# A change to a kernel

A Trainium2 kernel in Tile for eight cores. Each change is traced through the code before it is run; then its result is given, and at the end why.

## The inputs

From the reference program:

~~~python
D_MODEL = 1024
BATCH = 1
SEQ = 512
DEPTH = 1
GRID_W = 64
CTX_LEN = 256
HEAD_DIM = 64
ROPE_THETA = 10000.0
NORM_EPS = 1e-6
Q_BLOCK = 128
DIFF_HEADS = 4
DIFF_V_DIM = 2 * HEAD_DIM
DIFF_WIDTH = DIFF_HEADS * DIFF_V_DIM
GQA_Q_HEADS = 8
GQA_KV_HEADS = 2
GQA_GROUP = GQA_Q_HEADS // GQA_KV_HEADS
GQA_WIDTH = GQA_Q_HEADS * HEAD_DIM
MIX_WIDTH = DIFF_WIDTH + GQA_WIDTH
GQA_KV_WIDTH = GQA_KV_HEADS * HEAD_DIM
IN_COLS = 3 * DIFF_WIDTH + GQA_WIDTH + 2 * GQA_KV_WIDTH
_IN_SPLITS = (DIFF_WIDTH, 2 * DIFF_WIDTH, 3 * DIFF_WIDTH,
              3 * DIFF_WIDTH + GQA_WIDTH, 3 * DIFF_WIDTH + GQA_WIDTH + GQA_KV_WIDTH)
PEER_HEADS = 8
PEER_N_KEYS = 128
PEER_N_EXPERTS = PEER_N_KEYS * PEER_N_KEYS
PEER_QUERY_DIM = 256
PEER_HALF = PEER_QUERY_DIM // 2
PEER_TOPK = 16
PEER_CHUNK = 128
kernel_name = "hymba_diffattn_gqa_peer_dit"
_drawn_inputs = setup_float32
def setup_float32(seed: int = 0) -> dict:
    key = jax.random.key(0)
    ks = jax.random.split(key, 24)
    D = D_MODEL
    nrm = lambda k, shape, s: jax.random.normal(k, shape, jnp.float32) * s
    return {
        "x": nrm(ks[0], (BATCH, SEQ, D), 1.0),
        "c": nrm(ks[1], (BATCH, D), 1.0),
        "ctx": nrm(ks[2], (BATCH, CTX_LEN, D), 1.0),
        "c_ctx": nrm(ks[3], (D,), 1.0),
        "w_mod": nrm(ks[4], (DEPTH, D, 6 * D), 0.5 * D ** -0.5),
        "b_mod": nrm(ks[5], (DEPTH, 6 * D), 0.01),
        "norm1_g": 1.0 + nrm(ks[6], (DEPTH, D), 0.02),
        "norm2_g": 1.0 + nrm(ks[7], (DEPTH, D), 0.02),
        "w_in": nrm(ks[8], (DEPTH, D, IN_COLS), D ** -0.5),
        "w_out": nrm(ks[9], (DEPTH, MIX_WIDTH, D), MIX_WIDTH ** -0.5),
        "diff_lq1": nrm(ks[10], (DEPTH, HEAD_DIM), 0.1),
        "diff_lk1": nrm(ks[11], (DEPTH, HEAD_DIM), 0.1),
        "diff_lq2": nrm(ks[12], (DEPTH, HEAD_DIM), 0.1),
        "diff_lk2": nrm(ks[13], (DEPTH, HEAD_DIM), 0.1),
        "diff_subln_g": 1.0 + nrm(ks[14], (DEPTH, DIFF_V_DIM), 0.02),
        "gqa_q_norm_g": 1.0 + nrm(ks[15], (DEPTH, HEAD_DIM), 0.02),
        "gqa_k_norm_g": 1.0 + nrm(ks[16], (DEPTH, HEAD_DIM), 0.02),
        "peer_wq": nrm(ks[17], (DEPTH, D, PEER_HEADS * PEER_QUERY_DIM), D ** -0.5),
        "peer_subkeys": nrm(ks[18], (DEPTH, PEER_HEADS, 2, PEER_N_KEYS, PEER_HALF), PEER_HALF ** -0.5),
        "peer_u": nrm(ks[19], (DEPTH, PEER_N_EXPERTS, D), D ** -0.5),
        "peer_v": nrm(ks[20], (DEPTH, PEER_N_EXPERTS, D), (PEER_HEADS * PEER_TOPK) ** -0.5),
        "final_norm_g": 1.0 + nrm(ks[21], (D,), 0.02),
    }
def setup_float32(seed=0):
    import zlib
    import numpy as np
    out = dict(_drawn_inputs(seed))
    spreads = {}
    factors = {'b_mod': 5.908,
     'norm1_g': 8.0,
     'norm2_g': 8.0,
     'diff_lq1': 8.0,
     'diff_lq2': 4.989,
     'diff_subln_g': 8.0,
     'gqa_q_norm_g': 8.0,
     'gqa_k_norm_g': 8.0,
     'peer_wq': 3.715,
     'peer_subkeys': 3.704,
     'peer_u': 4.157,
     'peer_v': 3.704,
     'final_norm_g': 2.743}
    for name, (base, spread) in spreads.items():
        noise = np.random.default_rng([zlib.crc32(name.encode()), seed]).standard_normal(out[name].shape)
        drawn = base * np.exp(spread * noise) if base else spread * noise
        out[name] = __import__('jax').numpy.asarray(drawn.astype(out[name].dtype))
    for name, factor in factors.items():
        out[name] = (out[name] * factor).astype(out[name].dtype)
    return out
def setup_inputs():
    return {k: jnp.asarray(v).astype(jnp.bfloat16) for k, v in setup_float32(0).items()}
~~~

## The kernel

This version passes the check below. Parts that the changes do not touch are left out, as marked.

~~~python
import contextlib
import math
import ml_dtypes
import numpy as np
import concourse.bass as bass
from concourse import mybir
BF = mybir.dt.bfloat16
F16 = mybir.dt.float16
F32 = mybir.dt.float32
U32 = mybir.dt.uint32
I32 = mybir.dt.int32
AF = mybir.ActivationFunctionType
OP = mybir.AluOpType
AX = mybir.AxisListType
EPS = 1e-6
LIMIT = 172032
KEEP = ("x1T", "h2", "gfr", "qT", "wq")
def input_shard_spec():
    eight = ("core_a", "core_b", "hbm")
    return {
        "peer_wq": (None, None, eight),
        "peer_subkeys": (None, eight, None, None, None),
        "peer_u": (None, eight, None),
        "peer_v": (None, eight, None),
    }
# ... lines 26 to 29 left out
    rows, cols = n // 64, n % 64
# ... lines 31 to 41 left out
def kernel(tc, ins, outs):
    nc = tc.nc
    V, S, P, T, SY = nc.vector, nc.scalar, nc.gpsimd, nc.tensor, nc.sync
# ... lines 45 to 55 left out
    iota = np.tile(np.arange(128, dtype=np.float32), (128, 1))
    iota16 = np.tile(np.repeat(np.arange(16, dtype=np.float32), 16), (128, 1))
# ... lines 58 to 62 left out
    with contextlib.ExitStack() as st:
        cp = st.enter_context(tc.sbuf_pool(name="cp", bufs=1))
        fx = st.enter_context(tc.sbuf_pool(name="fx", bufs=1))
        wk = st.enter_context(tc.sbuf_pool(name="wk", bufs=2))
        ps = st.enter_context(tc.psum_pool(name="ps", bufs=1))
        def bank(shape, dt, name, tag="b"):
            return ps.tile(shape, dt, name=name, tag=tag, bufs=2)
        def bank2(name):
            return ps.tile([128, 1024], F32, name=name, tag="s2", bufs=2)
        held, freed = [], []
        def big(shape, dt, name):
            size = -(-int(np.prod(shape[1:])) * mybir.dt.size(dt) // 32) * 32
            if size <= 600 or name in KEEP:
                return fx.tile(shape, dt, name=name)
            spots = {0, LIMIT - size} | {b for _, b, _ in held} | {a - size for a, _, _ in held if a >= size}
            spots |= {e for pair in freed for e in pair}
            best = None
            for lo in spots:
                hi = lo + size
                if hi > LIMIT or any(a < hi and lo < b for a, b, _ in held):
                    continue
                age = max([n + 1 for n, (a, b) in enumerate(freed) if a < hi and lo < b], default=0)
                key = (age, lo if size > 2100 else -lo, lo)
                if best is None or key < best:
                    best = key
            assert best is not None, (name, size, sorted(held))
            lo = best[2]
            held.append((lo, lo + size, name))
            return cp.tile(shape, dt, name=name, offset=lo)
        def done(*names):
            for n in names:
                for h in [x for x in held if x[2] == n]:
                    held.remove(h)
                    freed.append(h[:2])
        mod1 = big([128, 8, 4], F32, "mod1")
        mod2 = big([128, 8, 4], F32, "mod2")
        oR = big([128, 768], F16, "oR")
        hT = big([128, 8, 512], F16, "hT")
        cr = [big([128, 3, 16], BF, f"cr{q}") for q in range(4)]
        Gr = [big([128, 8, 256], BF, f"Gr{q}") for q in range(4)]
        pr = [[big([128, 512], BF, f"pr{q}{h}") for h in range(2)] for q in range(4)]
        yr = [big([128, 1024], BF, f"yr{q}") for q in range(4)]
        shared = [mod1[:], mod2[:], oR[:], hT[:]] + [t[:] for t in cr + Gr + sum(pr, []) + yr]
        cc = st.enter_context(tc.collective(replica_groups=[list(range(8))], shared_outs=shared, sems=24))
        sem = list(cc.sems)
        def send(dst, src, i, **kw):
            inc = cc.remote_dma_broadcast_einops(dst, src, remote_sem=sem[i], **kw)
            cc.wait_inc(sem[i], inc, acquire=[dst])
        ms = tc.manual_schedule()
        ms.__enter__()
        S.preload_act_table_set("natural_log_exp_and_others")
        pid = SY.partition_id()
        rows = big([81, 128], BF, "rows")
        S.dma_start(out=rows[0:8, :], in_=ins["c"][0].rearrange("(k p) -> k p", p=128))
        S.dma_start(out=rows[8:16, :], in_=ins["c_ctx"][:].rearrange("(k p) -> k p", p=128))
        bcst_t = big([128, 1536], BF, "bcst_t")
        SY.dma_start(out=bcst_t[:, 0:128], in_=bcst_d[:, 0:128])
# ... lines 120 to 123 left out
        for i in range(2):
            SY.dma_start(out=xn[1 + i][:], in_=ins["x"][0].rearrange("(q p) d -> p q d", p=128)[:, 2 * i : 2 * i + 2, :])
        SY.dma_start(out=rows[16:64, :], in_=ins["b_mod"][0].rearrange("(k p) -> k p", p=128))
        SY.dma_start(out=rows[64:72, :], in_=ins["norm1_g"][0].rearrange("(k p) -> k p", p=128))
        idb = bcst_t[:, 0:128]
        iofx = bcst_t[:, 128:384].rearrange("p (a k) -> p a k", a=16)
        rselb = bcst_t[:, 384:1408].rearrange("p (g f) -> p g f", g=8)
# ... lines 131 to 134 left out
        QL = big([128, 4, 2, 128], F16, "QL")
        P.memset(QL[:], 0.0)
        def rsqrt_mean(dst, src, n):
            S.activation(dst, src, AF.Ln, scale=1.0 / n, bias=epst[: dst.shape[0], :])
            S.activation(dst, dst, AF.Exp, scale=-0.5)
        rp = bank([128, 16], BF, "rp")
        T.transpose(rp[:], rows[0:16, :], idb[0:16, 0:16])
        cols = big([128, 81], F32, "cols")
# ... lines 143 to 148 left out
        CV = big([128, 8, 2, 2], F16, "CV")
# ... lines 150 to 168 left out
        idh = big([128, 128], F16, "idh")
# ... lines 170 to 200 left out
        idf = cst_t[:, 0:128]
# ... lines 202 to 207 left out
        def sq(q):
            junk = wk.tile([128, 1024], BF, name="junk", bufs=1)
            S.activation(junk[:], xn[q // 2][:, q % 2, :], AF.Square, accum_out=ss[:, q : q + 1])
        def xtrans(q, copy=V.tensor_copy):
            xp = bank([128, 8, 128], BF, "xp", tag="u")
            for k in range(8):
                T.transpose(xp[:, k, :], xn[q // 2][:, q % 2, k * 128 : (k + 1) * 128], idb)
            copy(xT[:, :, q * 128 : (q + 1) * 128], xp[:])
# ... lines 216 to 225 left out
        A = big([128, 8, 2], F32, "A")
        AH = big([128, 8, 2], F32, "AH")
        AL = big([128, 8, 2], F32, "AL")
        B = big([128, 8, 2], F32, "B")
        SH = big([128, 8, 2, 2], F16, "SH")
# ... lines 231 to 240 left out
        FH = [big([128, 8, 128], F16, f"FH{i}") for i in range(3)]
        FL = [big([128, 8, 128], F16, f"FL{i}") for i in range(3)]
        FV = [big([128, 8, 192], F16, f"FV{i}") for i in range(2)]
        def fold(i, c0, w, late=False):
            for k in range(8):
                V.tensor_scalar_mul(FH[i][:, k, :], wi[:, k, c0 : c0 + 128], AH[:, k, w : w + 1])
            for k in range(0, 8, 2):
                V.tensor_scalar_mul(FL[i][:, k, :], wi[:, k, c0 : c0 + 128], AL[:, k, w : w + 1])
            if not late:
                fold_odd(i, c0, w)
        def fold_odd(i, c0, w):
            for k in range(1, 8, 2):
                S.activation(FL[i][:, k, :], wi[:, k, c0 : c0 + 128], AF.Copy, scale=AL[:, k, w : w + 1])
# ... lines 254 to 262 left out
        def shift(c0, c1):
            for k in range(8):
                T.matmul(shp[:, c0:c1], lhsT=SH[:, k, :, :].rearrange("p w h -> p (w h)"), rhs=wi[:, k, c0:c1], start=(k == 0), stop=(k == 7))
            S.copy(shw[:, 0, c0:c1], shp[:, c0:c1])
            V.tensor_sub(shw[:, 1, c0:c1], shp[:, c0:c1], shw[:, 0, c0:c1])
        def spread(dst, parts):
            for w, c0, c1, o in parts:
                for a in range(2):
                    T.matmul(dst[:, o : o + c1 - c0], lhsT=selt[:, w * 128 : (w + 1) * 128], rhs=shw[:, a, c0:c1], start=(a == 0), stop=(a == 1))
        CT = big([128, 2, 4, 2, 64], F32, "CT")
        ST = big([128, 2, 4, 2, 64], F32, "ST")
# ... lines 274 to 287 left out
        for w in range(2):
            P.tensor_mul(FV[w][:], wi[:, :, 256:448], A[:, :, w].unsqueeze(2).to_broadcast([128, 8, 192]))
        done("xn0", "xn1", "xn2", "rope")
        Y = big([128, 2, 4, 2, 64], F32, "Y")
        Yc = big([128, 2, 2, 64], F32, "Yc")
        VV = big([128, 6, 192], F16, "VV")
        ssg = big([128, 10], F32, "ssg")
        rsg = big([128, 10], F32, "rsg")
        Z = big([128, 2, 4, 2, 64], F32, "Z")
        t2 = big([128, 2, 4, 2, 64], F32, "t2")
        sqc = big([128, 2, 64], F32, "sqc")
        QH = big([128, 4, 2, 2, 64], F16, "QH")
        KN = big([128, 6, 2, 2, 64], F16, "KN")
        KT = [big([128, 768], F16, f"KT{hd}") for hd in range(2)]
        QHT = [big([128, 2, 512], F16, f"QT{hd}") for hd in range(2)]
        PK, PQ, PV = [None] * 2, [None] * 2, [None] * 3
        def project(dst, q, parts):
            for n_, W_ in enumerate(parts):
                for k in range(8):
                    T.matmul(dst, lhsT=xT[:, k, q * 128 : (q + 1) * 128], rhs=W_[:, k, :],
                             start=(n_ == 0 and k == 0), stop=(n_ == len(parts) - 1 and k == 7))
        fh = lambda t: t.rearrange("p h d -> p (h d)")
        def split_k(sl, Zk):
            S.copy(KN[:, sl, :, 0, :], Zk)
            V.tensor_sub(KN[:, sl, :, 1, :], Zk, KN[:, sl, :, 0, :])
        def trans_k(lo, n, copy):
            kp = bank([128, 2, n * 128], F16, "kp", tag="u")
            for hd in range(2):
                for j in range(n):
                    T.transpose(kp[:, hd, j * 128 : (j + 1) * 128], KN[:, lo + j, hd, :, :].rearrange("p a d -> p (a d)"), idh[:])
            for hd in range(2):
                copy(KT[hd][:, lo * 128 : (lo + n) * 128], kp[:, hd, :])
        def split_q(sl):
            zf = Z[:, 0, sl, :, :].rearrange("p q h d -> p (q h) d")
            qh = QH[:, sl, :, :, :].rearrange("p q h a d -> p (q h) a d")
            S.copy(qh, zf.unsqueeze(2).to_broadcast([128, zf.shape[1], 2, 64]))
            V.tensor_sub(QL[:, sl, :, 0:64], Z[:, 0, sl, :, :], QH[:, sl, :, 0, :])
        def trans_q(a):
            for hd in range(2):
                qp = bank([128, 2, 256], F16, "qp", tag="u")
                for j in range(2):
                    T.transpose(qp[:, 0, j * 128 : (j + 1) * 128], QH[:, 2 * a + j, hd, :, :].rearrange("p a d -> p (a d)"), idh[:])
                    T.transpose(qp[:, 1, j * 128 : (j + 1) * 128], QL[:, 2 * a + j, hd, :], idh[:])
                (S.copy if hd == 0 else V.tensor_copy)(QHT[hd][:, :, a * 256 : (a + 1) * 256], qp[:])
        def rope_views(g, j):
            sl = slice(2 * j, 2 * j + 2)
            f = lambda t: t[:, g, sl, :, :].rearrange("p q h d -> p (q h d)")
            hv = lambda t: f(t).rearrange("p (a h i) -> p a h i", h=2, i=16)
            return sl, f, hv
        def rope_swap(g, j, o, eng=V):
            sl, f, hv = rope_views(g, j)
            sqx = wk.tile([128, 2, 64], F32, name="sqx", bufs=2)
            S.activation(sqx[:], Y[:, g, sl, 1, :], AF.Square)
            eng.tensor_mul(hv(t2)[:, :, 0, :], hv(Y)[:, :, 1, :], hv(ST)[:, :, 0, :])
            V.tensor_mul(hv(t2)[:, :, 1, :], hv(Y)[:, :, 0, :], hv(ST)[:, :, 1, :])
            V.tensor_reduce(ssg[:, o : o + 2], sqx[:], axis=AX.X, op=OP.add)
        def rope_sum(g, j):
            sl, f, hv = rope_views(g, j)
            V.tensor_mul(f(Z), f(Y), f(CT))
            V.tensor_add(f(Z), f(Z), f(t2))
        def rope_norm(g, j, o):
            Zg = Z[:, g, 2 * j : 2 * j + 2, 1, :]
            V.tensor_mul(Zg, Zg, rsg[:, o : o + 2].unsqueeze(2).to_broadcast([128, 2, 64]))
        def rs_norm(o, n):
            rsqrt_mean(rsg[:, o : o + n], ssg[:, o : o + n], 64)
        def evac(g, j):
            src, off = (PK[j], shb_k[:, 0, :]) if g else (PQ[j], shb_v[:, 0:128])
            (PK if g else PQ)[j] = None
            for i in range(2):
                q = 2 * j + i
                V.scalar_tensor_tensor(fh(Y[:, g, q, :, :]), src[:, i * 128 : (i + 1) * 128], rs[:, 2 + q : 3 + q], off, op0=OP.mult, op1=OP.add)
        def project_v(t):
            if PV[t // 2] is None:
                PV[t // 2] = bank([128, 384], F32, "pv", tag="s2" if t // 2 == 2 else "b")
            project(PV[t // 2][:, (t % 2) * 192 : (t % 2 + 1) * 192], t, (FV[1 if t < 2 else 0],))
        def evac_v(t):
            o = 320 if t < 2 else 128
            V.scalar_tensor_tensor(VV[:, t, :], PV[t // 2][:, (t % 2) * 192 : (t % 2 + 1) * 192], rs[:, t : t + 1],
                                   shb_v[:, o : o + 192], op0=OP.mult, op1=OP.add)
            if t % 2:
                PV[t // 2] = None
        def mod2_part(mps2, j):
            for k in range(8):
                for h in range(2):
                    T.matmul(mps2[:, j : j + 1], lhsT=wm2[:, k, j * 128 : (j + 1) * 128], rhs=CV[:, k, h, 0:1],
                             start=(k == 0 and h == 0), stop=(k == 7 and h == 1))
        shift(0, 128)
        PKc = bank([128, 256], F32, "pkc", tag="s2")
        for q in range(2):
            project(PKc[:, q * 128 : (q + 1) * 128], q, (FH[1], FL[1]))
        PK[0] = bank([128, 256], F32, "pk0", tag="s2")
        project(PK[0][:, 0:128], 2, (FH[0], FL[0]))
        sk = bank([128, 256], F32, "sk")
# ... lines 381 to 401 left out
        spread(sv, ((0, 128, 448, 0), (1, 256, 448, 320)))
        rope_sum(1, 0)
        rope_norm(1, 0, 4)
        for j in range(2):
            V.scalar_tensor_tensor(Yc[:, j, 1, :], Yc[:, j, 1, :], rsg[:, 6 + j : 7 + j], gkf[:, 0, 1, :], op0=OP.mult, op1=OP.mult)
        evac(1, 1)
        split_k(slice(0, 2), Yc[:])
        split_k(slice(2, 4), Z[:, 1, 0:2, :, :])
        rope_swap(1, 1, 8)
        rs_norm(8, 2)
        S.copy(shb_v[:], sv[:])
        del sv, sk
        rope_sum(1, 1)
        PQ[0] = bank([128, 256], F32, "pq0", tag="u")
        for q in range(2):
            project(PQ[0][:, q * 128 : (q + 1) * 128], 2 + q, (FH[2], FL[2]))
        rope_norm(1, 1, 8)
        split_k(slice(4, 6), Z[:, 1, 2:4, :, :])
        evac(0, 0)
        rope_swap(0, 0, 0)
        rs_norm(0, 2)
        trans_k(0, 4, V.tensor_copy)
        PQ[1] = bank([128, 256], F32, "pq1", tag="s2")
        for q in range(2):
            project(PQ[1][:, q * 128 : (q + 1) * 128], 4 + q, (FH[2], FL[2]))
        trans_k(4, 2, S.copy)
        for t in (4, 5, 0, 1):
            project_v(t)
        rope_sum(0, 0)
        rope_norm(0, 0, 0)
        split_q(slice(0, 2))
        for t in (4, 5):
            evac_v(t)
        trans_q(0)
        evac(0, 1)
        done("FH0", "FH1", "FH2", "FL0", "FL1", "FL2")
        osb = big([128, 4, 192], F16, "osb")
        pts = [big([128, 768], F16, f"pt{i}") for i in range(4)]
        pTs = [big([128, 768], F16, f"pT{i}") for i in range(3)]
        st_ = {}
        def score(u):
            hd, q = u % 2, u // 2
            sp = bank2("sp")
            for a in range(2):
                lq = QHT[hd][:, a, q * 128 : (q + 1) * 128]
                T.matmul(sp[:, 0:512], lhsT=lq, rhs=KT[hd][:, 0:512], start=(a == 0), stop=(a == 1))
                T.matmul(sp[:, 512:768], lhsT=lq, rhs=KT[hd][:, 512:768], start=(a == 0), stop=(a == 1))
            nm = wk.tile([128, 1], F32, name="nm", bufs=4)
            V.tensor_reduce(nm[:], sp[:, 0:768], axis=AX.X, op=OP.max, negate=True)
            sm = wk.tile([128, 1], F32, name="sm", bufs=4)
            S.activation(pts[u % 4][:], sp[:, 0:768], AF.Exp, bias=nm[:], accum_out=sm[:])
            st_[u] = sm
        def ptrans(u):
            pt, pT = pts[u % 4], pTs[u % 3]
            pp = bank([128, 768], F16, "pp", tag="u")
            for kt in range(6):
                T.transpose(pp[:, kt * 128 : (kt + 1) * 128], pt[:, kt * 128 : (kt + 1) * 128], idh[:])
            (S.copy if u in (1, 3, 5) else V.tensor_copy)(pT[:], pp[:])
            V.reciprocal(st_[u][:], st_[u][:])
        def values(u):
            hd, q = u % 2, u // 2
            c0, c1 = (0, 128) if hd == 0 else (128, 192)
            op_ = bank([128, 128], F32, "op_")
            for kt in range(6):
                T.matmul(op_[:, 0 : c1 - c0], lhsT=pTs[u % 3][:, kt * 128 : (kt + 1) * 128], rhs=VV[:, kt, c0:c1], start=(kt == 0), stop=(kt == 5))
            S.activation(osb[:, q, c0:c1], op_[:, 0 : c1 - c0], AF.Copy, scale=st_[u][:])
        def prepare():
            rp3 = bank([128, 81], BF, "rp3")
            T.transpose(rp3[:], rows[0:81, :], idb[0:81, 0:81])
            V.tensor_copy(cols[:, 72:81], rp3[:, 72:81])
            n2 = cols[:, 72:80]
            sub = cols[:, 80:81]
            lpr = big([128, 2, 64], F32, "lpr")
            lv = lamv[:].rearrange("p (a b) d -> p a b d", b=2)
            V.tensor_mul(lpr[:], lv[:, :, 0, :], lv[:, :, 1, :])
            ls = big([128, 2], F32, "ls")
            V.tensor_reduce(ls[:], lpr[:], axis=AX.X, op=OP.add)
            S.activation(ls[:], ls[:], AF.Exp)
            nlam = big([128, 1], F32, "nlam")
            lam_init = 0.8 - 0.6 * math.exp(0.0)
            V.tensor_sub(nlam[:], ls[:, 1:2], ls[:, 0:1])
            V.tensor_scalar_add(nlam[:], nlam[:], -lam_init)
            subg = big([128, 1], F32, "subg")
            V.tensor_scalar_mul(subg[:], sub, 1.0 - lam_init)
            xoT = big([128, 8, 64], BF, "xoT")
            xop = bank([128, 8, 64], BF, "xop")
            for k in range(8):
                T.transpose(xop[:, k, :], xo[:, k * 128 : (k + 1) * 128], idb[0:64, 0:64])
            S.copy(xoT[:], xop[:])
            skT = big([128, 2, 128], BF, "skT")
            skp = bank([128, 2, 128], BF, "skp")
            for a in range(2):
                T.transpose(skp[:, a, :], skn[:, a, :], idb)
            S.copy(skT[:], skp[:])
            fgp = bank([128, 8], BF, "fgp")
            T.transpose(fgp[:], fgr[:], idb[0:8, 0:8])
            fgc = big([128, 8], F32, "fgc")
            V.tensor_copy(fgc[:], fgp[:])
            return n2, nlam, subg, xoT, skT, fgc
        score(0)
        score(1)
        for t in range(2, 4):
            project_v(t)
        rope_swap(0, 1, 2)
        for t in range(2):
            evac_v(t)
        score(2)
        ptrans(0)
        for t in range(2, 4):
            evac_v(t)
        rs_norm(2, 2)
        rope_sum(0, 1)
        rope_norm(0, 1, 2)
        done("xT", "wi", "shw", "selt", "FV0", "FV1")
        score(3)
        split_q(slice(2, 4))
        ptrans(1)
        values(0)
        trans_q(1)
        for u in range(4, 8):
            score(u)
            ptrans(u - 2)
            values(u - 3)
        for u in (6, 7):
            ptrans(u)
            values(u - 1)
        values(7)
        send(oR[:], osb[:].rearrange("p q d -> p (q d)"), 2, rearrange="R (S p) f -> S (R p) f")
        done("KN", "QH", "QL", "KT0", "KT1", "QT0", "QT1", "VV", "pt0", "pt1", "pt2", "pt3", "pT0", "pT1", "pT2")
        done("CT", "ST", "Y", "Yc", "Z", "t2", "sqc", "gkf", "shb_k", "shb_v", "wm2")
        u_src = ins["peer_u"][0].rearrange("(i p) d -> p i d", p=128)
        uT, uns = [], []
        def u_load(c, after=None):
            uT.append(big([128, 8, 256], BF, f"uT{c}"))
            uns.append(big([128, 2, 1024], BF, f"un{c}"))
            if after is not None:
                P.tensor_copy(uns[c][:, 0, 0:1], after)
            SY.dma_start(out=uns[c][:], in_=u_src[:, c * 2 : c * 2 + 2, :])
        def u_trans(i, eng, tag="u"):
            up = bank([128, 8, 128], BF, "up", tag=tag)
            for k in range(8):
                T.transpose(up[:, k, :], uns[i // 2][:, i % 2, k * 128 : (k + 1) * 128], idb)
            eng(uT[i // 2][:, :, (i % 2) * 128 : (i % 2 + 1) * 128], up[:])
            if i % 2 == 1:
                done(f"un{i // 2}")
        for c in range(4):
            u_load(c)
        n2, nlam, subg, xoT, skT, fgc = prepare()
        mps2 = bank([128, 4], F32, "mps2")
        for j in range(4):
            mod2_part(mps2, j)
        mine2 = big([128, 4], F32, "mine2")
        V.tensor_copy(mine2[:], mps2[:])
        send(mod2[:], mine2[:], 1, repeat="R p f -> S p R f")
        del mps2
        iox = big([128, 128, 16], BF, "iox")
        P.tensor_copy(iox[:], bcst_t[:, 1408:1536].unsqueeze(2).to_broadcast([128, 128, 16]))
        ebase = big([128, 16], F32, "ebase")
        P.memset(ebase[:], math.e)
        oRv = oR[:].rearrange("p (q d) -> p q d", q=4)
        dp = bank([128, 4, 128], F16, "dp")
        gp = bank([128, 4, 64], F32, "gp")
        idv = idh[:].rearrange("p (r s t) -> p r s t", r=4, s=2)
        for q in range(4):
            T.transpose(dp[:, q, :], oRv[:, q, 0:128], idh[:])
        for s in range(2):
            for q in range(4):
                T.matmul(gp[s * 64 : (s + 1) * 64, q, :], lhsT=oRv[:, q, 128:192], rhs=idv[:, :, s, :], start=True, stop=True)
        dpv = dp[:].rearrange("p q (h s t) -> p q h s t", h=4, s=2)
        OT = big([128, 2, 4, 4, 16], F16, "OT")
        od = big([128, 16, 16], F32, "od")
        dpv = dp[:].rearrange("p q (h s t) -> p (q h) s t", h=4, s=2)
        nl1 = big([128, 16, 16], F32, "nl1")
        V.tensor_scalar_mul(nl1[:], dpv[:, :, 1, :], nlam[:])
        V.tensor_add(od[:], nl1[:], dpv[:, :, 0, :])
        S.copy(OT[:, 1, :, :, :], gp[:].rearrange("p q (r t) -> p q r t", r=4))
        u_trans(0, S.copy)
        sqd = big([128, 256], BF, "sqd")
        odf = od[:].rearrange("p a t -> p (a t)")
        V.tensor_mul(sqd[:], odf, odf)
        dsp = bank([128, 256], F32, "dsp")
        T.matmul(dsp[:], lhsT=ones[:], rhs=sqd[:], start=True, stop=True)
        xps_ = bank([128, 8, 64], F32, "xps_")
        def out_proj(part):
            for dt in range(8):
                for h in range(4):
                    T.matmul(xps_[:, dt, :], lhsT=wo[:, part * 4 + h, dt * 128 : (dt + 1) * 128], rhs=OT[:, part, :, h, :],
                             start=(part == 1 and dt == 0 and h == 0), stop=(part == 0 and dt == 7 and h == 3))
# ... lines 590 to 593 left out
        rsqrt_mean(rsd[:], dsp[:], 128)
        V.scalar_tensor_tensor(OT[:, 0, :, :, :].rearrange("p q h t -> p (q h t)"), odf, subg[:],
                               rsd[:], op0=OP.mult, op1=OP.mult)
        out_proj(0)
        m2 = big([128, 32], F32, "m2")
        V.tensor_add(m2[:], mod2[:].rearrange("p r f -> p (r f)"), bm[:, 16:48])
        g1, B2, g2 = m2[:, 0:8], m2[:, 8:16], m2[:, 24:32]
        reps = [big([128, 16, 8], F32, f"rep{a}") for a in range(2)]
        for a, src in enumerate((g2, fgc[:])):
            P.tensor_copy(reps[a][:], src.unsqueeze(1).to_broadcast([128, 16, 8]))
        A2 = big([128, 8], F32, "A2")
        V.scalar_tensor_tensor(A2[:], m2[:, 16:24], 1.0, n2, op0=OP.add, op1=OP.mult)
        x1T = big([128, 8, 64], F32, "x1T")
        sq1 = big([128, 8, 64], BF, "sq1")
        xa = big([128, 8, 64], F32, "xa")
        xst = big([128, 4, 16, 8], F32, "xst")
        halves = [slice(0, 4), slice(4, 8)]
        for hs in halves:
            V.tensor_mul(x1T[:, hs, :], xps_[:, hs, :], g1[:, hs].unsqueeze(2).to_broadcast([128, 4, 64]))
            V.tensor_add(x1T[:, hs, :], x1T[:, hs, :], xoT[:, hs, :])
            S.activation(sq1[:, hs, :], x1T[:, hs, :], AF.Square)
        P.tensor_copy(xst[:], x1T[:].rearrange("p g (q t) -> p q t g", q=4))
        V.tensor_mul(xa[:], x1T[:], A2[:].unsqueeze(2).to_broadcast([128, 8, 64]))
        s1p = bank([128, 64], F32, "s1p")
        for k in range(8):
            T.matmul(s1p[:], lhsT=ones[:], rhs=sq1[:, k, :], start=(k == 0), stop=(k == 7))
        rs2 = big([128, 64], F32, "rs2")
        rsqrt_mean(rs2[:], s1p[:], 1024)
        V.tensor_mul(xa[:], xa[:], rs2[:].unsqueeze(1).to_broadcast([128, 8, 64]))
        h2 = big([128, 8, 64], F16, "h2")
        V.tensor_add(h2[:], xa[:], B2.unsqueeze(2).to_broadcast([128, 8, 64]))
        done("wo", "osb", "xoT", "OT", "nl1", "od", "sqd", "rsd", "sq1", "xa", "xo")
        send(hT[:], h2[:].rearrange("p k t -> p (k t)"), 3, repeat="R p f -> S p R f")
        act = big([128, 4, 16, 128], BF, "act")
        for i in range(1, 10):
            u_trans(i, S.copy if i % 2 == 1 else V.tensor_copy, ("u", "s2")[i // 2 % 2])
        x1g = big([128, 4, 128], F32, "x1g")
        xpg = bank([128, 4, 128], F32, "xpg")
        for q in range(4):
            T.transpose(xpg[:, q, :], xst[:, q, :, :].rearrange("p t g -> p (t g)"), idf)
        V.tensor_copy(x1g[:], xpg[:])
        gfr = big([128, 2, 128], F32, "gfr")
        gfp = bank([128, 2, 128], F32, "gfp")
        for a in range(2):
            T.transpose(gfp[:, a, :], reps[a][:].rearrange("p t g -> p (t g)"), idf)
        V.tensor_copy(gfr[:], gfp[:])
        def hk(k):
            return hT[:, :, k * 64 : (k + 1) * 64]
        qT = big([128, 2, 4, 8, 16], F16, "qT")
        for a in range(2):
            qp_ = bank([128, 8, 4, 16], F32, "qp_")
            for k in range(8):
                T.matmul(qp_[:], lhsT=wq[:, k, a * 128 : (a + 1) * 128], rhs=hk(k), start=(k == 0), stop=(k == 7))
            (S.copy if a else V.tensor_copy)(qT[:, a, :, :, :].rearrange("p q r t -> p r q t"), qp_[:])
        scs, parts = {}, {}
        def route_scores(q):
            sc = bank([128, 2, 128], F32, "sc")
            for a in range(2):
                T.matmul(sc[:, a, :], lhsT=qT[:, a, q, :, :].rearrange("p r t -> p (r t)"), rhs=skT[:, a, :], start=True, stop=True)
            scs[q] = sc
        def route_top(q):
            sc = scs[q]
            v16 = wk.tile([128, 2, 16], F32, name="v16")
            ix = wk.tile([128, 2, 16], U32, name="ix")
            w1 = wk.tile([128, 2, 128], F32, name="w1", bufs=1)
            both = range(2)
            for a in both:
                V.max(v16[:, a, 0:8], sc[:, a, :])
            for a in both:
                V.match_replace(w1[:, a, :], in_to_replace=v16[:, a, 0:8], in_values=sc[:, a, :], imm_value=-3e38)
            for a in both:
                V.max_index(ix[:, a, 0:8], v16[:, a, 0:8], sc[:, a, :])
            for a in both:
                V.max(v16[:, a, 8:16], w1[:, a, :])
            for a in both:
                V.max_index(ix[:, a, 8:16], v16[:, a, 8:16], w1[:, a, :])
            ixf = wk.tile([128, 2, 16], BF, name="ixf")
            V.tensor_copy(ixf[:], ix[:])
            cand = wk.tile([128, 16, 16], F32, name="cand")
            V.tensor_tensor(cand[:], v16[:, 0, :].unsqueeze(2).to_broadcast([128, 16, 16]),
                            v16[:, 1, :].unsqueeze(1).to_broadcast([128, 16, 16]), op=OP.add)
            cf = cand[:].rearrange("p a b -> p (a b)")
            best = wk.tile([128, 16], F32, name="best")
            pos = wk.tile([128, 16], U32, name="pos")
            w2 = wk.tile([128, 256], F32, name="w2")
            V.max(best[:, 0:8], cf)
            V.max_index(pos[:, 0:8], best[:, 0:8], cf)
            V.match_replace(w2[:], in_to_replace=best[:, 0:8], in_values=cf, imm_value=-3e38)
            V.max(best[:, 8:16], w2[:])
            V.max_index(pos[:, 8:16], best[:, 8:16], w2[:])
            ex = wk.tile([128, 16], F32, name="ex")
            zs = wk.tile([128, 1], F32, name="zs")
            V.tensor_scalar(ex[:], best[:], best[:, 0:1], None, op0=OP.subtract)
            P.tensor_tensor(ex[:], ebase[:], ex[:], op=OP.pow)
            ab = wk.tile([128, 2, 16], U32, name="ab")
            V.tensor_scalar(ab[:, 0, :], pos[:], 4, None, op0=OP.logical_shift_right)
            V.tensor_scalar(ab[:, 1, :], pos[:], 15, None, op0=OP.bitwise_and)
            abf = wk.tile([128, 2, 16], BF, name="abf")
            V.tensor_copy(abf[:], ab[:])
            ct = wk.tile([128, 3, 16], BF, name="ct")
            eq = wk.tile([128, 2, 16, 16], BF, name="eq")
            V.tensor_tensor(eq[:], abf[:].unsqueeze(2).to_broadcast([128, 2, 16, 16]),
                            iofx.unsqueeze(1).to_broadcast([128, 2, 16, 16]), op=OP.is_equal)
            V.tensor_mul(eq[:], eq[:], ixf[:].unsqueeze(3).to_broadcast([128, 2, 16, 16]))
            with nc.allow_low_precision("key indices below 128 are exact in bf16"):
                V.tensor_reduce(ct[:, 0:2, :], eq[:].rearrange("p c a k -> p c k a"), axis=AX.X, op=OP.add)
            parts[q] = ct, ex, zs
        def route_gate(q):
            ct, ex, zs = parts[q]
            V.tensor_reduce(zs[:], ex[:], axis=AX.X, op=OP.add)
            V.reciprocal(zs[:], zs[:])
            V.tensor_scalar_mul(ct[:, 2, :], ex[:], zs[:])
        def route_send(q):
            ct = parts[q][0]
            tp = bank([16, 3, 128], BF, "tp")
            for a in range(3):
                T.transpose(tp[:, a, :], ct[:, a, :], idb)
            cto = wk.tile([16, 3, 128], BF, name="cto", bufs=4)
            V.tensor_copy(cto[:], tp[:])
            send(cr[q][:], cto[:], 4 + q, rearrange="R k c (S t) -> S (R k) c t")
        hot = {}
        def one_hot(q):
            At = big([128, 128, 16], BF, f"At{q}")
            Bt = big([128, 128, 16], BF, f"Bt{q}")
            bc = lambda c: cr[q][:, c, :].unsqueeze(1).to_broadcast([128, 128, 16])
            V.tensor_tensor(Bt[:], iox[:], bc(1), op=OP.is_equal)
            V.tensor_tensor(At[:], iox[:], bc(0), op=OP.is_equal)
            hot[q] = At, Bt, big([128, 8, 16, 16], BF, f"Gs{q}")
        def one_hot_gate(q):
            At = hot[q][0]
            V.tensor_tensor(At[:], At[:], cr[q][:, 2, :].unsqueeze(1).to_broadcast([128, 128, 16]), op=OP.mult)
        def gates(q, part, n):
            At, Bt, Gs = hot[q]
            for g in range(part * n, part * n + n, n):
                gps = bank2("gps")[:].rearrange("p (t f) -> p t f", t=8) if n == 8 else bank([128, 4, 128], F32, "gps4", tag="u")[:]
                for t in range(n):
                    T.matmul(gps[:, t, :], lhsT=Bt[:, :, g + t], rhs=At[:, :, g + t], start=True, stop=True)
                S.copy(Gs[:, :, :, g : g + n].rearrange("p s i t -> p t (s i)"), gps)
            if part == 16 // n - 1:
                send(Gr[q][:], Gs[:].rearrange("p s i t -> p s (i t)"), 8 + q, rearrange="R p S f -> S p R f")
                done(f"At{q}", f"Bt{q}", f"Gs{q}")
        vt = []
        v_src = ins["peer_v"][0].rearrange("(i p) d -> p i d", p=128)
        def expert_in(i):
            ap_ = bank([128, 8, 4, 16], F32, "ap_", tag="u")
            for k in range(8):
                T.matmul(ap_[:], lhsT=uT[i // 2][:, k, (i % 2) * 128 : (i % 2 + 1) * 128], rhs=hk(k), start=(k == 0), stop=(k == 7))
            S.activation(act[:, :, i, :].rearrange("p q (r t) -> p r q t", t=16), ap_[:], AF.Gelu)
            if i % 2 == 0:
                t = big([128, 2, 1024], BF, f"vt{i // 2}")
                S.copy(t[:, 0, 0:1], act[:, 0, i, 0:1])
                SY.dma_start(out=t[:], in_=v_src[:, i : i + 2, :])
                vt.append(t)
            else:
                done(f"uT{i // 2}")
        Ws = {}
        def weigh(q, lo, hi):
            if lo == 0:
                Ws[q] = big([128, 16, 128], BF, f"W{q}")
            V.tensor_mul(Ws[q][:, lo:hi, :].rearrange("p i (r t) -> p i r t", t=16),
                         act[:, q, lo:hi, :].rearrange("p i (r t) -> p i r t", t=16),
                         Gr[q][:].rearrange("p r (i t) -> p i r t", t=16)[:, lo:hi])
        route_scores(0)
        route_scores(1)
        route_top(0)
        route_gate(0)
        for i in range(16):
            if i < 6:
                u_trans(10 + i, S.copy, "s2")
            expert_in(i)
            if i == 3:
                route_send(0)
                route_top(1)
                one_hot(0)
                route_gate(1)
                one_hot_gate(0)
            if i == 7:
# ... lines 771 to 791 left out
        def finish_sum(q):
            rp_ = bank([128, 128], F32, "rp_")
            for g in range(8):
                T.matmul(rp_[:], lhsT=rselb[:, g, :], rhs=pr[q][g // 4][:, g % 4 * 128 : (g % 4 + 1) * 128], start=(g == 0), stop=(g == 7))
            y = wk.tile([128, 128], F32, name="y")
            V.tensor_mul(y[:], rp_[:], gfr[:, 0, :])
            V.tensor_add(y[:], y[:], x1g[:, q, :])
            ysq = wk.tile([128, 128], F32, name="ysq")
            ys = wk.tile([128, 1], F32, name="ys")
            S.activation(ysq[:], y[:], AF.Square, accum_out=ys[:])
            ysum[q] = y, ys
        def finish_norm(q):
            y, ys = ysum[q]
            yp = bank([128, 1], F32, "yp")
            T.matmul(yp[:], lhsT=blk8, rhs=ys[:], start=True, stop=True)
            yr_s = wk.tile([128, 1], F32, name="yr_s")
            rsqrt_mean(yr_s[:], yp[:], 1024)
            yo = wk.tile([128, 128], BF, name="yo")
            V.scalar_tensor_tensor(yo[:], y[:], yr_s[:], gfr[:, 1, :], op0=OP.mult, op1=OP.mult)
            send(yr[q][:], yo[:], 20 + q, repeat="R (p g) f -> S (R p) (g f)", sizes={"g": 8})
            SY.dma_start(out=out[0, q * 128 : (q + 1) * 128, :], in_=yr[q][:])
        for q in range(4):
            for h in range(2):
                n = 2 * q + h
                vp = bank([128, 512], F32, "vp", tag="s2")
                pb = wk.tile([128, 512], BF, name="pb", bufs=4)
# ... lines 818 to 839 left out
~~~

## The check

Each version is built for the chip and then run in the instruction-level simulator with its race detector on. The run must end, and the outputs must be finite and agree with the reference within bounds. A version can fail by a data race, a semaphore race, a deadlock, NaN or inf, wrong values, a read of memory that it has not written, or a refusal by the build. The simulator fills memory that was never written with NaN and refuses most reads of bytes that still belong to an earlier tile. Tile gives a tile its slot at its first write; tiles of one tag take their slots in the order in which the code first writes them, while other ready work may be reordered; a deadlock over slots is found when the kernel is built.

## Change 1, to the kernel above

~~~diff
--- before.py
+++ after.py
@@ -97,13 +97,13 @@
         mod1 = big([128, 8, 4], F32, "mod1")
         mod2 = big([128, 8, 4], F32, "mod2")
         oR = big([128, 768], F16, "oR")
-        hT = big([128, 8, 512], F16, "hT")
+        hT = [big([128, 8, 256], F16, f"hT{i}") for i in range(2)]
         cr = [big([128, 3, 16], BF, f"cr{q}") for q in range(4)]
         Gr = [big([128, 8, 256], BF, f"Gr{q}") for q in range(4)]
         pr = [[big([128, 512], BF, f"pr{q}{h}") for h in range(2)] for q in range(4)]
         yr = [big([128, 1024], BF, f"yr{q}") for q in range(4)]
-        shared = [mod1[:], mod2[:], oR[:], hT[:]] + [t[:] for t in cr + Gr + sum(pr, []) + yr]
-        cc = st.enter_context(tc.collective(replica_groups=[list(range(8))], shared_outs=shared, sems=24))
+        shared = [mod1[:], mod2[:], oR[:], hT[0][:], hT[1][:]] + [t[:] for t in cr + Gr + sum(pr, []) + yr]
+        cc = st.enter_context(tc.collective(replica_groups=[list(range(8))], shared_outs=shared, sems=25))
         sem = list(cc.sems)
         def send(dst, src, i, **kw):
             inc = cc.remote_dma_broadcast_einops(dst, src, remote_sem=sem[i], **kw)
@@ -317,18 +317,24 @@
                     T.transpose(kp[:, hd, j * 128 : (j + 1) * 128], KN[:, lo + j, hd, :, :].rearrange("p a d -> p (a d)"), idh[:])
             for hd in range(2):
                 copy(KT[hd][:, lo * 128 : (lo + n) * 128], kp[:, hd, :])
-        def split_q(sl):
+        def split_q_hi(sl):
             zf = Z[:, 0, sl, :, :].rearrange("p q h d -> p (q h) d")
             qh = QH[:, sl, :, :, :].rearrange("p q h a d -> p (q h) a d")
             S.copy(qh, zf.unsqueeze(2).to_broadcast([128, zf.shape[1], 2, 64]))
+        def split_q_lo(sl):
             V.tensor_sub(QL[:, sl, :, 0:64], Z[:, 0, sl, :, :], QH[:, sl, :, 0, :])
         def trans_q(a):
+            qps = []
             for hd in range(2):
                 qp = bank([128, 2, 256], F16, "qp", tag="u")
                 for j in range(2):
                     T.transpose(qp[:, 0, j * 128 : (j + 1) * 128], QH[:, 2 * a + j, hd, :, :].rearrange("p a d -> p (a d)"), idh[:])
                     T.transpose(qp[:, 1, j * 128 : (j + 1) * 128], QL[:, 2 * a + j, hd, :], idh[:])
-                (S.copy if hd == 0 else V.tensor_copy)(QHT[hd][:, :, a * 256 : (a + 1) * 256], qp[:])
+                qps.append(qp)
+            return qps
+        def evac_q(a, qps):
+            for hd in range(2):
+                (S.copy if hd == 0 else V.tensor_copy)(QHT[hd][:, :, a * 256 : (a + 1) * 256], qps[hd][:])
         def rope_views(g, j):
             sl = slice(2 * j, 2 * j + 2)
             f = lambda t: t[:, g, sl, :, :].rearrange("p q h d -> p (q h d)")
@@ -341,10 +347,15 @@
             eng.tensor_mul(hv(t2)[:, :, 0, :], hv(Y)[:, :, 1, :], hv(ST)[:, :, 0, :])
             V.tensor_mul(hv(t2)[:, :, 1, :], hv(Y)[:, :, 0, :], hv(ST)[:, :, 1, :])
             V.tensor_reduce(ssg[:, o : o + 2], sqx[:], axis=AX.X, op=OP.add)
-        def rope_sum(g, j):
+        def rope_mul(g, j):
             sl, f, hv = rope_views(g, j)
             V.tensor_mul(f(Z), f(Y), f(CT))
+        def rope_add(g, j):
+            sl, f, hv = rope_views(g, j)
             V.tensor_add(f(Z), f(Z), f(t2))
+        def rope_sum(g, j):
+            rope_mul(g, j)
+            rope_add(g, j)
         def rope_norm(g, j, o):
             Zg = Z[:, g, 2 * j : 2 * j + 2, 1, :]
             V.tensor_mul(Zg, Zg, rsg[:, o : o + 2].unsqueeze(2).to_broadcast([128, 2, 64]))
@@ -429,34 +440,42 @@
             project_v(t)
         rope_sum(0, 0)
         rope_norm(0, 0, 0)
-        split_q(slice(0, 2))
+        split_q_hi(slice(0, 2))
+        evac(0, 1)
+        split_q_lo(slice(0, 2))
         for t in (4, 5):
             evac_v(t)
-        trans_q(0)
-        evac(0, 1)
+        qps = trans_q(0)
+        evac_q(0, qps)
+        rope_swap(0, 1, 2)
+        rs_norm(2, 2)
+        rope_mul(0, 1)
         done("FH0", "FH1", "FH2", "FL0", "FL1", "FL2")
         osb = big([128, 4, 192], F16, "osb")
         pts = [big([128, 768], F16, f"pt{i}") for i in range(4)]
         pTs = [big([128, 768], F16, f"pT{i}") for i in range(3)]
         st_ = {}
+        sps, pps = {}, {}
         def score(u):
             hd, q = u % 2, u // 2
-            sp = bank2("sp")
+            sp = sps[u] = bank2("sp")
             for a in range(2):
                 lq = QHT[hd][:, a, q * 128 : (q + 1) * 128]
                 T.matmul(sp[:, 0:512], lhsT=lq, rhs=KT[hd][:, 0:512], start=(a == 0), stop=(a == 1))
                 T.matmul(sp[:, 512:768], lhsT=lq, rhs=KT[hd][:, 512:768], start=(a == 0), stop=(a == 1))
+        def soft(u):
+            sp = sps.pop(u)
             nm = wk.tile([128, 1], F32, name="nm", bufs=4)
             V.tensor_reduce(nm[:], sp[:, 0:768], axis=AX.X, op=OP.max, negate=True)
             sm = wk.tile([128, 1], F32, name="sm", bufs=4)
             S.activation(pts[u % 4][:], sp[:, 0:768], AF.Exp, bias=nm[:], accum_out=sm[:])
             st_[u] = sm
         def ptrans(u):
-            pt, pT = pts[u % 4], pTs[u % 3]
-            pp = bank([128, 768], F16, "pp", tag="u")
+            pp = pps[u] = bank([128, 768], F16, "pp", tag="u")
             for kt in range(6):
-                T.transpose(pp[:, kt * 128 : (kt + 1) * 128], pt[:, kt * 128 : (kt + 1) * 128], idh[:])
-            (S.copy if u in (1, 3, 5) else V.tensor_copy)(pT[:], pp[:])
+                T.transpose(pp[:, kt * 128 : (kt + 1) * 128], pts[u % 4][:, kt * 128 : (kt + 1) * 128], idh[:])
+        def pcopy(u):
+            (S.copy if u in (2, 5) else V.tensor_copy)(pTs[u % 3][:], pps.pop(u)[:])
             V.reciprocal(st_[u][:], st_[u][:])
         def values(u):
             hd, q = u % 2, u // 2
@@ -465,12 +484,8 @@
             for kt in range(6):
                 T.matmul(op_[:, 0 : c1 - c0], lhsT=pTs[u % 3][:, kt * 128 : (kt + 1) * 128], rhs=VV[:, kt, c0:c1], start=(kt == 0), stop=(kt == 5))
             S.activation(osb[:, q, c0:c1], op_[:, 0 : c1 - c0], AF.Copy, scale=st_[u][:])
-        def prepare():
-            rp3 = bank([128, 81], BF, "rp3")
-            T.transpose(rp3[:], rows[0:81, :], idb[0:81, 0:81])
-            V.tensor_copy(cols[:, 72:81], rp3[:, 72:81])
-            n2 = cols[:, 72:80]
-            sub = cols[:, 80:81]
+        lam_init = 0.8 - 0.6 * math.exp(0.0)
+        def lam():
             lpr = big([128, 2, 64], F32, "lpr")
             lv = lamv[:].rearrange("p (a b) d -> p a b d", b=2)
             V.tensor_mul(lpr[:], lv[:, :, 0, :], lv[:, :, 1, :])
@@ -478,9 +493,15 @@
             V.tensor_reduce(ls[:], lpr[:], axis=AX.X, op=OP.add)
             S.activation(ls[:], ls[:], AF.Exp)
             nlam = big([128, 1], F32, "nlam")
-            lam_init = 0.8 - 0.6 * math.exp(0.0)
             V.tensor_sub(nlam[:], ls[:, 1:2], ls[:, 0:1])
             V.tensor_scalar_add(nlam[:], nlam[:], -lam_init)
+            return nlam
+        def prepare():
+            rp3 = bank([128, 81], BF, "rp3")
+            T.transpose(rp3[:], rows[0:81, :], idb[0:81, 0:81])
+            V.tensor_copy(cols[:, 72:81], rp3[:, 72:81])
+            n2 = cols[:, 72:80]
+            sub = cols[:, 80:81]
             subg = big([128, 1], F32, "subg")
             V.tensor_scalar_mul(subg[:], sub, 1.0 - lam_init)
             xoT = big([128, 8, 64], BF, "xoT")
@@ -497,36 +518,57 @@
             T.transpose(fgp[:], fgr[:], idb[0:8, 0:8])
             fgc = big([128, 8], F32, "fgc")
             V.tensor_copy(fgc[:], fgp[:])
-            return n2, nlam, subg, xoT, skT, fgc
+            return n2, subg, xoT, skT, fgc
         score(0)
         score(1)
-        for t in range(2, 4):
-            project_v(t)
-        rope_swap(0, 1, 2)
-        for t in range(2):
+        soft(0)
+        project_v(2)
+        project_v(3)
+        rope_add(0, 1)
+        rope_norm(0, 1, 2)
+        split_q_hi(slice(2, 4))
+        soft(1)
+        evac_v(0)
+        split_q_lo(slice(2, 4))
+        score(2)
+        soft(2)
+        ptrans(0)
+        pcopy(0)
+        qps = trans_q(1)
+        evac_q(1, qps)
+        for t in range(1, 4):
             evac_v(t)
-        score(2)
-        ptrans(0)
-        for t in range(2, 4):
-            evac_v(t)
-        rs_norm(2, 2)
-        rope_sum(0, 1)
-        rope_norm(0, 1, 2)
+        del qps
         done("xT", "wi", "shw", "selt", "FV0", "FV1")
         score(3)
-        split_q(slice(2, 4))
+        soft(3)
         ptrans(1)
-        values(0)
-        trans_q(1)
+        pcopy(1)
         for u in range(4, 8):
             score(u)
+            soft(u)
+            values(u - 4)
             ptrans(u - 2)
-            values(u - 3)
-        for u in (6, 7):
-            ptrans(u)
-            values(u - 1)
+            pcopy(u - 2)
+        nlam = lam()
+        values(4)
+        ptrans(6)
+        pcopy(6)
+        values(5)
+        mps2 = bank([128, 4], F32, "mps2", tag="s2")
+        mod2_part(mps2, 0)
+        ptrans(7)
+        pcopy(7)
+        values(6)
+        mod2_part(mps2, 1)
         values(7)
         send(oR[:], osb[:].rearrange("p q d -> p (q d)"), 2, rearrange="R (S p) f -> S (R p) f")
+        for j in (2, 3):
+            mod2_part(mps2, j)
+        mine2 = big([128, 4], F32, "mine2")
+        V.tensor_copy(mine2[:], mps2[:])
+        send(mod2[:], mine2[:], 1, repeat="R p f -> S p R f")
+        del mps2
         done("KN", "QH", "QL", "KT0", "KT1", "QT0", "QT1", "VV", "pt0", "pt1", "pt2", "pt3", "pT0", "pT1", "pT2")
         done("CT", "ST", "Y", "Yc", "Z", "t2", "sqc", "gkf", "shb_k", "shb_v", "wm2")
         u_src = ins["peer_u"][0].rearrange("(i p) d -> p i d", p=128)
@@ -546,14 +588,9 @@
                 done(f"un{i // 2}")
         for c in range(4):
             u_load(c)
-        n2, nlam, subg, xoT, skT, fgc = prepare()
-        mps2 = bank([128, 4], F32, "mps2")
-        for j in range(4):
-            mod2_part(mps2, j)
-        mine2 = big([128, 4], F32, "mine2")
-        V.tensor_copy(mine2[:], mps2[:])
-        send(mod2[:], mine2[:], 1, repeat="R p f -> S p R f")
-        del mps2
+        n2, subg, xoT, skT, fgc = prepare()
+        u_trans(0, V.tensor_copy)
+        u_trans(1, S.copy)
         iox = big([128, 128, 16], BF, "iox")
         P.tensor_copy(iox[:], bcst_t[:, 1408:1536].unsqueeze(2).to_broadcast([128, 128, 16]))
         ebase = big([128, 16], F32, "ebase")
@@ -575,7 +612,7 @@
         V.tensor_scalar_mul(nl1[:], dpv[:, :, 1, :], nlam[:])
         V.tensor_add(od[:], nl1[:], dpv[:, :, 0, :])
         S.copy(OT[:, 1, :, :, :], gp[:].rearrange("p q (r t) -> p q r t", r=4))
-        u_trans(0, S.copy)
+        u_trans(2, S.copy)
         sqd = big([128, 256], BF, "sqd")
         odf = od[:].rearrange("p a t -> p (a t)")
         V.tensor_mul(sqd[:], odf, odf)
@@ -619,26 +656,17 @@
             T.matmul(s1p[:], lhsT=ones[:], rhs=sq1[:, k, :], start=(k == 0), stop=(k == 7))
         rs2 = big([128, 64], F32, "rs2")
         rsqrt_mean(rs2[:], s1p[:], 1024)
-        V.tensor_mul(xa[:], xa[:], rs2[:].unsqueeze(1).to_broadcast([128, 8, 64]))
         h2 = big([128, 8, 64], F16, "h2")
-        V.tensor_add(h2[:], xa[:], B2.unsqueeze(2).to_broadcast([128, 8, 64]))
+        for i, hs in enumerate(halves):
+            V.tensor_mul(xa[:, hs, :], xa[:, hs, :], rs2[:].unsqueeze(1).to_broadcast([128, 4, 64]))
+            V.tensor_add(h2[:, hs, :], xa[:, hs, :], B2[:, hs].unsqueeze(2).to_broadcast([128, 4, 64]))
+            send(hT[i][:], h2[:, hs, :].rearrange("p k t -> p (k t)"), (3, 24)[i], repeat="R p f -> S p R f")
         done("wo", "osb", "xoT", "OT", "nl1", "od", "sqd", "rsd", "sq1", "xa", "xo")
-        send(hT[:], h2[:].rearrange("p k t -> p (k t)"), 3, repeat="R p f -> S p R f")
         act = big([128, 4, 16, 128], BF, "act")
-        for i in range(1, 10):
+        for i in range(3, 10):
             u_trans(i, S.copy if i % 2 == 1 else V.tensor_copy, ("u", "s2")[i // 2 % 2])
-        x1g = big([128, 4, 128], F32, "x1g")
-        xpg = bank([128, 4, 128], F32, "xpg")
-        for q in range(4):
-            T.transpose(xpg[:, q, :], xst[:, q, :, :].rearrange("p t g -> p (t g)"), idf)
-        V.tensor_copy(x1g[:], xpg[:])
-        gfr = big([128, 2, 128], F32, "gfr")
-        gfp = bank([128, 2, 128], F32, "gfp")
-        for a in range(2):
-            T.transpose(gfp[:, a, :], reps[a][:].rearrange("p t g -> p (t g)"), idf)
-        V.tensor_copy(gfr[:], gfp[:])
         def hk(k):
-            return hT[:, :, k * 64 : (k + 1) * 64]
+            return hT[k // 4][:, :, k % 4 * 64 : (k % 4 + 1) * 64]
         qT = big([128, 2, 4, 8, 16], F16, "qT")
         for a in range(2):
             qp_ = bank([128, 8, 4, 16], F32, "qp_")
@@ -753,14 +781,26 @@
             V.tensor_mul(Ws[q][:, lo:hi, :].rearrange("p i (r t) -> p i r t", t=16),
                          act[:, q, lo:hi, :].rearrange("p i (r t) -> p i r t", t=16),
                          Gr[q][:].rearrange("p r (i t) -> p i r t", t=16)[:, lo:hi])
+        u_trans(10, S.copy, "s2")
         route_scores(0)
         route_scores(1)
         route_top(0)
         route_gate(0)
         for i in range(16):
-            if i < 6:
-                u_trans(10 + i, S.copy, "s2")
+            if i < 5:
+                u_trans(11 + i, S.copy, "s2")
             expert_in(i)
+            if i == 1:
+                x1g = big([128, 4, 128], F32, "x1g")
+                xpg = bank([128, 4, 128], F32, "xpg", tag="s2")
+                for q in range(4):
+                    T.transpose(xpg[:, q, :], xst[:, q, :, :].rearrange("p t g -> p (t g)"), idf)
+                S.copy(x1g[:], xpg[:])
+                gfr = big([128, 2, 128], F32, "gfr")
+                gfp = bank([128, 2, 128], F32, "gfp", tag="s2")
+                for a in range(2):
+                    T.transpose(gfp[:, a, :], reps[a][:].rearrange("p t g -> p (t g)"), idf)
+                S.copy(gfr[:], gfp[:])
             if i == 3:
                 route_send(0)
                 route_top(1)
~~~

### Trace

**Step 1. The hunks in order.**
- `hT` becomes two tiles of [128,8,256] F16. `shared` lists both, and `sems` goes from 24 to 25.
- `split_q` becomes `_hi` (ScalarE) and `_lo` (VectorE). `trans_q` returns its two `qp` tiles (tag u), and `evac_q` copies them out.
- `rope_sum` is cut into `rope_mul` and `rope_add`.
- `evac(0, 1)`, `rope_swap(0, 1, 2)`, `rs_norm(2, 2)` and `rope_mul(0, 1)` move ahead of the scores.
- `score` is cut into `score` and `soft` (tiles `nm`, `sm`, `bufs=4`). `ptrans` is cut into `ptrans` and `pcopy`.
- `lam()` leaves `prepare`.
- The attention order is rewritten with `values(u - 4)`. `mps2` takes tag s2 and its send comes earlier.
- `u_trans(0..2)` move earlier. `h2` is made and sent in two halves, on semaphores 3 and 24.
- `x1g` and `gfr` move to trip `i == 1` of the expert loop, with PSUM tag s2.

**Step 2. The halves of `hT`.** Each tile is 8·256·2 = 4096 bytes, so the pair is the former 8192. `h2[:, hs, :]` flattens to 256 columns, f = (k mod 4)·64 + t. The receiver lands at [p, R, f] of `hT[i]`. `hk(0)` reads `hT[0][:, :, 0:64]`, `hk(3)` reads `hT[0][:, :, 192:256]`, and `hk(7)` reads `hT[1][:, :, 192:256]`. These are the same values as before. The printed sends use indices 1, 2, 3, 4–7, 8–11 and 20–23. With `sems=25`, index 24 exists and clashes with none of them. `xa` and `B2` are sliced by the same `hs`.

**Step 3. The q path.** Does `trans_q(0)` read QH and QL after both are written? `split_q_hi(slice(0, 2))`, `evac(0, 1)` and `split_q_lo(slice(0, 2))` all stand before it. `evac(0, 1)` writes only Y[:, 0, 2:4], so the lo subtraction of Z[:, 0, 0:2] is untouched. For the second pair, `rope_swap(0, 1, 2)` reads that Y and fills t2 and ssg[2:4], `rs_norm(2, 2)` fills rsg[2:4], `rope_mul` writes Z and `rope_add` adds t2. Then come `rope_norm`, hi, lo, `trans_q(1)` and `evac_q(1)`. `score(2)` and `score(3)` need q = 1, columns 128:256, from `evac_q(0)`. `score(4)` needs 256:384, from `evac_q(1)`, printed earlier. Every read has its writer.

**Step 4. PSUM tags.** Tag s2 runs `pq1`, `pv` (t = 4, 5), sp0, sp1, and so on. sp0 needs `evac(0, 1)` and sp1 needs `evac_v(5)`; both precede. sp2 needs `soft(0)`, which precedes `score(2)`. From trip 4 on, `score(u)` needs `soft(u - 2)`, already issued. `mps2` follows sp7 and needs `soft(6)`. Tag u runs qp, qp, pp0, qp, qp, pp1; each tile is copied out before the second one after it is written. Tag b: PV[1] follows PV[0], and `values(0)` comes after `evac_v(1)`. The four `mod2_part` groups run one after another in one bank. The Trainium skill's page on PSUM says that a new first matmul clears written-bits but not data, so finished columns survive. No slot fault appears in PSUM.

**Step 5. The probability buffers.** `pts[u % 4]` is rewritten by `soft(u)` after `ptrans(u - 4)`. In trip 4, pts[0] was read by `ptrans(0)` before the loop. `pTs[u % 3]`: in trip 5, `pcopy(3)` rewrites pTs[0], which `values(0)` read in trip 4. In trip 6, `pcopy(4)` rewrites pTs[1] after `values(1)` of trip 5. In the tail, `pcopy(6)` follows `values(3)` and `pcopy(7)` follows `values(4)`. These orders hold.

**Step 6. The `sm` tiles.** `sm = wk.tile([128, 1], F32, name="sm", bufs=4)` is first written by the `accum_out=sm[:]` of the Exp. Its last reader is in `values(u)`: `S.activation(osb[:, q, c0:c1], ..., AF.Copy, scale=st_[u][:])`. Does a slot come free in time?
- `soft(0)` to `soft(3)` take slots 0 to 3. No `values` call stands before the loop; the old `values(0)` there is removed.
- Trip u = 4: `score(4)`, `soft(4)`, `values(0)`. The Exp of `soft(4)` makes the fifth `sm`. All four slots are held; the oldest, sm0, still has its reader in `values(0)`, printed after it.
- Both instructions are on ScalarE. The Exp waits for sm0's release, and the release waits for the Copy of `values(0)`, which is behind the Exp in the same stream. The PSUM page of the Trainium skill calls the ScalarE queue strict FIFO, so the Copy cannot overtake once queued that way.
- Trip u = 7 has the same shape: `soft(7)` needs sm3, and `values(3)` stands after it.

**Step 7. Does the old order or a reordering bear on this?** Before the change, `values(0)` stood ahead of trip 4, and trip u ended with `values(u - 3)`, so each fifth `sm` came after its reader. The bound of four was exactly met. A scheduler free to move ready work could lift `values(0)` ahead of the Exp, since pTs[0] and VV are ready. The kernel, however, enters `ms = tc.manual_schedule()` at the top, which reads as keeping the written order on each engine. `nm` has no such trouble, because nm0's last reader is the Exp of `soft(0)`.

**Step 8. The remaining places.** All four `mod2_part` calls now stand before `done(... "wm2")`. `lam()` reads `lamv`, which no printed `done` frees, and `nlam` exists before its use. `u_trans(0)` to `u_trans(2)` read `uns[0]` and `uns[1]`, loaded just above. The ranges 3–9, 10 and 11–15 complete the sixteen. `u_load(4)` and later loads fall in lines left out, and the old code already reached i = 9 there. `xst` and `reps` have no printed release before `i == 1`, and gfr is first needed in `finish_sum`. ScalarE may read the F32 PSUM tiles `xpg` and `gfp`. `x1g` is 2048 bytes allocated later; the space total cannot be formed.

**Step 9. Weighing.** Data flow, indices, semaphores and PSUM slots close. The one fault is the fifth `sm`: four slots, with its release behind the waiting Exp on the same engine. Under the written order this is a cycle that the build should find at `soft(4)`. The forecast is a deadlock; the remaining doubt is whether the builder may lift `values(0)` ahead.

Verdict before the run: it deadlocks (chance of passing: 14 in 100).

### Result

The version deadlocked.

~~~text
concourse.bass_interp.DeadlockException: Deadlock detected!
Tile sm_871 (needed by I-872, InstActivation from kernel.py::471) is waiting for a slot of tag 'sm' (without tag= or offset=, a tile's tag is its name) of pool 'wk' (bufs=4); all of that tag's slots are held by sm_785, sm_809, sm_820, sm_853.
Tile sp_916 (needed by I-917, InstMatmult from kernel.py::464) is waiting for a slot of tag 's2' of pool 'ps' (bufs=2); all of that tag's slots are held by sp_864, sp_890.
If the tiles on a line above must be live at the same time, raise bufs= for their tag or give some of them another tag.
Core 0, ins I-880, InstActivation from kernel.py::486 deadlocked waiting for instruction I-872, InstActivation from kernel.py::471 to start in instruction I-880
Core 0, ins I-888, InstTensorCopy from kernel.py::478 deadlocked waiting for instruction I-880, InstActivation from kernel.py::486 to start in instruction I-888
Core 0, ins I-898, InstActivation from kernel.py::471 deadlocked waiting for instruction I-872, InstActivation from kernel.py::471 to start in instruction I-898
Core 0, ins I-898, InstActivation from kernel.py::471 deadlocked waiting for instruction I-888, InstTensorCopy from kernel.py::478 to start in instruction I-898
Core 0, ins I-906, InstActivation from kernel.py::486 deadlocked waiting for instruction I-898, InstActivation from kernel.py::471 to start in instruction I-906
Core 0, ins I-918, InstMatmult from kernel.py::465 deadlocked waiting for instruction I-917, InstMatmult from kernel.py::464 to start in instruction I-918
Core 0, ins I-919, InstMatmult from kernel.py::464 deadlocked waiting for instruction I-918, InstMatmult from kernel.py::465 to start in instruction I-919
Core 0, ins I-919, InstMatmult from kernel.py::464 deadlocked waiting for instruction I-917, InstMatmult from kernel.py::464 to start in instruction I-919
[cut]
~~~

## Trying a fix

Step 6 found this. I-872 is the Exp of `soft(4)`, wanting sm_871 while four `sm` tiles are held; I-880, the Copy of `values(0)`, waits behind it. `sp_916`'s wait follows. Putting `values(u - 4)` before `soft(u)` frees the slot without more SBUF.

~~~diff
--- before.py
+++ after.py
@@ -547,6 +547,6 @@
         for u in range(4, 8):
             score(u)
+            values(u - 4)
             soft(u)
-            values(u - 4)
             ptrans(u - 2)
             pcopy(u - 2)
~~~

Each Exp from `soft(4)` to `soft(7)` now follows the Copy that releases its slot, and `values(u - 4)` needs only a `pTs` tile filled in an earlier trip. TensorE's order and every tile size stay unchanged, so no space or PSUM count grows. The remaining risk is a later fault behind this deadlock, such as a left-out placement in the expert loop. Chance of passing: 86 in 100.

The patched version passed the check.

The run confirms that the swap removes the cycle and that no second fault lay behind it for the check; the patched version was not run on a chip. The patch cures the fault for the check. It gives up having each Exp queued ahead of the Copy; by the count of live tiles `bufs=5` on `sm` would keep that, but it was not run. "needs only a `pTs` tile filled in an earlier trip": it also reads `VV` and `st_`, and `pcopy(0)` and `pcopy(1)` stand before the loop.

## Why change 1 failed

The rule, stated with the check, is that a tile gets its slot at its first write, in written order within a tag. A slot comes free only after the old tile's last use, so where the written order is kept on an engine, that use may not stand behind the first write of the tile that needs its slot. After the change the Exp of `soft(4)` needs the slot of sm0, and the Copy of `values(0)`, its last reader, stands behind it on ScalarE. In the earlier kernel `values(0)` stood before the loop and trip u ended with `values(u - 3)`, so each fifth `sm` came after its reader.

On a chip. The build stops while the instructions are being ordered, so no program exists and nothing reaches a chip.

The trace in hindsight. Step 6 decided it. Step 1 is false in one detail: `evac(0, 1)` already stood ahead of the scores and only moves further up, before `trans_q(0)`; nothing turns on it. Step 4 holds for the written order, in which `soft(u - 2)` stands before `score(u)`. The doubt left open in steps 7 and 9, whether `values(0)` could be lifted ahead of the Exp, is settled by the message, which has the Copy waiting for the Exp to start. Step 8 left the space total and the loads in left-out lines open; the passing run of the patched version settles both for the check.

To carry over. When a stage such as a softmax is split so that a tile's producer moves ahead of an earlier tile's consumer, count the small tiles live at each trip, such as the row sums, against their `bufs`, not only the large buffers and PSUM banks.
